# A change to a kernel

A Trainium2 kernel in raw Bass. Each change is traced through the code before it is run; then its result is given, and at the end why.

## The inputs

From the reference program:

~~~python
D_MODEL = 1024
BATCH = 1
SEQ = 1024
DEPTH = 2
CHUNK = 64
HEAD_DIM = 64
N_HEADS_A = 8
N_HEADS_B = 8
N_HEADS_C = 16
N_KV_HEADS_C = 2
LEFT_CHUNKS_A = 8
REL_CLIP = 256
Q_BLOCK = 128
WINDOW_C = 128
WINDOW_CHUNKS_C = WINDOW_C // CHUNK
ROPE_THETA = 10000.0
NORM_EPS = 1e-6
NEG_INF = -1e30
W_A = N_HEADS_A * HEAD_DIM
W_B = N_HEADS_B * HEAD_DIM
W_QC = N_HEADS_C * HEAD_DIM
W_KVC = N_KV_HEADS_C * HEAD_DIM
D_IN_AB = 3 * W_A + 3 * W_B + N_HEADS_B + (W_A + W_B)
D_IN_C = W_QC + 2 * W_KVC + W_QC
kernel_name = "hybrid_chunked_relbias_fox_swa_sink_encoder"
_drawn_inputs = setup_inputs
def setup_inputs(seed: int = 0) -> dict:
    key = jax.random.key(seed)
    ks = jax.random.split(key, 12)
    f32 = jnp.float32
    x = jax.random.normal(ks[0], (BATCH, SEQ, D_MODEL), f32)
    norm_0 = 1.0 + 0.05 * jax.random.normal(ks[1], (D_MODEL,), f32)
    w_in_0 = jax.random.normal(ks[2], (D_MODEL, D_IN_AB), f32) * D_MODEL ** -0.5
    rel_bias_0 = 0.1 * jax.random.normal(ks[3], (N_HEADS_A, 2 * REL_CLIP + 1), f32)
    f_bias_0 = 2.0 + 0.5 * jax.random.normal(ks[4], (N_HEADS_B,), f32)
    w_out_0 = jax.random.normal(ks[5], (W_A + W_B, D_MODEL), f32) * (W_A + W_B) ** -0.5
    norm_1 = 1.0 + 0.05 * jax.random.normal(ks[6], (D_MODEL,), f32)
    w_in_1 = jax.random.normal(ks[7], (D_MODEL, D_IN_C), f32) * D_MODEL ** -0.5
    sinks_1 = 0.5 * jax.random.normal(ks[8], (N_HEADS_C,), f32)
    w_out_1 = jax.random.normal(ks[9], (W_QC, D_MODEL), f32) * W_QC ** -0.5
    norm_f = 1.0 + 0.05 * jax.random.normal(ks[10], (D_MODEL,), f32)
    return {"x": x, "norm_0": norm_0, "w_in_0": w_in_0, "rel_bias_0": rel_bias_0,
            "f_bias_0": f_bias_0, "w_out_0": w_out_0, "norm_1": norm_1,
            "w_in_1": w_in_1, "sinks_1": sinks_1, "w_out_1": w_out_1, "norm_f": norm_f}
def setup_inputs(seed=0):
    import zlib
    import numpy as np
    out = dict(_drawn_inputs(seed))
    spreads = {}
    factors = {'norm_0': 3.143, 'rel_bias_0': 8.0, 'norm_1': 6.322, 'sinks_1': 8.0}
    for name, (base, spread) in spreads.items():
        noise = np.random.default_rng([zlib.crc32(name.encode()), seed]).standard_normal(out[name].shape)
        drawn = base * np.exp(spread * noise) if base else spread * noise
        out[name] = __import__('jax').numpy.asarray(drawn.astype(out[name].dtype))
    for name, factor in factors.items():
        out[name] = (out[name] * factor).astype(out[name].dtype)
    return out
~~~

## The kernel

This version passes the check below. Parts that the changes do not touch are left out, as marked.

~~~python
from contextlib import ExitStack
import concourse.bass as bass
from concourse import mybir
F32 = mybir.dt.float32
F32R = mybir.dt.float32r
ALU = mybir.AluOpType
ACT = mybir.ActivationFunctionType
P = 128
HD = 64
SEQ = 1024
DM = 1024
NT = SEQ // P
NK = DM // P
HALF = SEQ // 2
HEADS = 16
PAIRS = HEADS // 2
# ... lines 17 to 25 left out
HI, LO = 0, 1
TERMS = ((HI, HI), (HI, LO), (LO, HI))
# ... lines 28 to 39 left out
def ended_group(slot):
    if slot in (2, 4, 6, 8):
        return slot // 2 - 1
    return 4 + slot - 9 if slot >= 9 else None
def build_trunk(nc, x, norm_0, w_in_0, rel_bias_0, f_bias_0, w_out_0, norm_1, w_in_1, sinks_1,
                w_out_1, norm_f, c_ident, c_causal, c_window, c_rope, out):
# ... lines 46 to 49 left out
    y_dram = nc.dram_tensor("y_gated", (2, SEQ, DM), F32, kind="Internal").ap()
    x1_dram = nc.dram_tensor("x_mid", (SEQ, DM), F32, kind="Internal").ap()
    ctx = ExitStack()
    with ctx:
# ... lines 54 to 58 left out
        def at(name, shape, dt, offset):
            return nc.alloc_sbuf_tensor_at(name, shape, dt, offset=offset)
# ... lines 61 to 68 left out
        hT0 = at("hT0", [P, 2, NK, SEQ], F32R, R0)
        Wo0 = at("Wo0", [P, 2, NK, DM], F32R, R0)
# ... lines 71 to 73 left out
        SG1 = [at(f"SG1_{b}", [P, NT, P], F32, R0 + 40960 + 4096 * b) for b in range(2)]
        ROPE = at("ROPE", [P, NT, 2, HD], F32, R0 + 49152)
        R1 = R0 + 65536
        xt0 = at("xt0", [P, NT, DM], F32, R1)
        QZ0 = [at(f"QZ0_{b}", [P, 2, SEQ], F32R, R1 + 8192 * b) for b in range(2)]
        KX0 = [at(f"KX0_{b}", [P, 2, 2, SEQ], F32R, R1 + 16384 + 16384 * b) for b in range(2)]
        V0 = [at(f"V0_{b}", [P, NT, 2, P], F32R, R1 + 49152 + 8192 * b) for b in range(2)]
        SG0 = [at(f"SG0_{b}", [P, NT, P], F32, R1 + 65536 + 4096 * b) for b in range(2)]
        hT1 = at("hT1", [P, 2, NK, SEQ], F32R, R1)
        Wo1 = at("Wo1", [P, 2, NK, DM], F32R, R1)
        R2 = R1 + 73728
        Wslot = [at(f"W_{b}", [P, 2, NK, 2 * P], F32R, R2 + 16384 * b) for b in range(2)]
        WoRaw = at("WoRaw", [P, NK, DM], F32, R2)
        yT = [at(f"yT_{b}", [P, 2, NK, P], F32R, R2 + 16384 + 8192 * b) for b in range(2)]
# ... lines 88 to 96 stand in the diff
        HN = at("HN", [P, 2, DM], F32, R5)
        X1 = at("X1", [P, 2, DM], F32, R5)
        R6 = R5 + 8192
        BIAS = at("BIAS", [P, 2, SEQ], F32, R6)
        GB = at("GB", [P, DM], F32, R6)
        HN1 = at("HN1", [P, 2, DM], F32, R6)
        fz = at("fz", [8, SEQ], F32, R4)
        fe = at("fe", [8, SEQ], F32, R4 + 4096)
        fa = at("fa", [8, SEQ], F32, R5)
        fl = at("fl", [8, SEQ], F32, R5 + 4096)
        Wf = at("Wf", [P, NK, 8], F32, R6 + 4096)
        WfR = at("WfR", [P, 2, NK, 8], F32R, R6 + 4096 + 512)
        extrow = at("extrow", [8, EXT], F32, R6 + 4096 + 1024)
        fb = at("fb", [8, 1], F32, R6 + 4096 + 1024 + 4 * EXT)
        R7 = R6 + 8192
        Y = at("Y", [P, NT, P], F32, R7)
        GB1 = at("GB1", [P, DM], F32, R7)
# ... lines 114 to 145 left out
        S = [bank(f"S{i}") for i in range(3)]
# ... lines 147 to 168 left out
        s_raw = sem("raw_weights_loaded")
        s_wh = sem("weights_hi_written")
        s_w = sem("weights_split")
        s_gb = sem("norm_weights_loaded")
# ... lines 173 to 183 left out
        s_proj = sem("projection_group_done")
# ... lines 185 to 197 left out
        s_y = sem("y_written")
        s_ysum = sem("pv_halves_added")
        s_yst = [sem(f"y_tile_stored{i}") for i in range(NT)]
        s_qt = sem("rotated_transposed")
        s_qhi = sem("rotated_hi_written")
        s_qlo = sem("rotated_lo_written")
        s_nsk = sem("sinks_of_pair_ready")
        s_wor = [sem(f"raw_out_weights{i}") for i in range(4)]
        s_wohi = [sem(f"out_weights_hi{k}") for k in range(NK)]
        s_wolo = [sem(f"out_weights_lo{k}") for k in range(NK)]
        s_qr = sem("rope_products")
        s_rope = sem("rotated_ready")
        s_yt = [sem(f"y_tile_loaded{b}") for b in range(2)]
        s_xr = [sem(f"x_tile_loaded{b}") for b in range(2)]
        s_x1st = sem("x1_stored")
        s_mm = sem("out_projection_done")
        s_x1 = sem("x1_ready")
        def load_w(sp, n, blocks):
# ... lines 216 to 229 stand in the diff
        def blocks_of(n):
            if n < 2 * PAIRS:
                p = column_pair(n // 2)
                o = P * p if p < PAIRS_A else 3 * W_A + P * (p - PAIRS_A)
                if n % 2 == 0:
                    return [cols(w_in_0, o), cols(w_in_0, o + W_A)]
                return [cols(w_in_0, o + 2 * W_A), cols(w_in_0, GATE0 + P * p)]
            if n == 2 * PAIRS:
                return [cols(w_in_1, KC), cols(w_in_1, VC)]
            p = column_pair(n - 2 * PAIRS - 1)
            return [cols(w_in_1, P * p), cols(w_in_1, GATE1 + P * p)]
        BLK1 = 2 * PAIRS
        GRP1 = 12 * PAIRS
        CH1 = CHUNKS * PAIRS
        ST1 = 2 * NT * PAIRS
        PER = NK * len(TERMS)
# ... lines 246 to 249 left out
        pe, act, dve, pool, sp = nc.tensor, nc.scalar, nc.vector, nc.gpsimd, nc.sync
# ... lines 251 to 261 left out
        def pe_group0(g, base, blocks, m0, m1):
            for m in range(m0, m1):
                k, (a, b) = m // len(TERMS), TERMS[m % len(TERMS)]
                if m == 0:
                    if g in (0, 4):
                        pe.wait_ge(s_w, blocks + g // 4)
                    wait(pe, s_j, base + g - 1)
                if g < 4:
                    which, half = g % 2, g // 2
                    mm = nc.tensor.matmul(J[g % 2][:], Wslot[0][:, a, k, P * which:P * which + P],
                                          hT0[:, b, k, HALF * half:HALF * half + HALF],
                                          start=(m == 0), stop=(m == PER - 1))
                else:
                    t = g - 4
                    mm = nc.tensor.matmul(J[g % 2][:, 0:2 * P], hT0[:, a, k, P * t:P * t + P],
                                          Wslot[1][:, b, k, :], start=(m == 0), stop=(m == PER - 1))
                if m == PER - 1:
                    mm.then_inc(s_proj, 1)
        def act_group0(g, base, b):
            act.wait_ge(s_proj, base + g + 1)
            if g < 4:
                which, half = g % 2, g // 2
                tok = slice(HALF * half, HALF * half + HALF)
                for h in range(2):
# ... lines 286 to 289 left out
                    else:
                        ins = nc.scalar.activation(KX0[b][own, HI, h, tok], J[g % 2][own, :], ACT.Copy)
                ins.then_inc(s_jhi, 1)
            else:
                nc.scalar.activation(V0[b][:, g - 4, HI, :], J[g % 2][:, 0:P], ACT.Copy, scale=0.5)
                nc.scalar.activation(SG0[b][:, g - 4, :], J[g % 2][:, P:2 * P], ACT.Tanh, scale=0.5)\
                    .then_inc(s_jhi, 1)
        def dve_group0(g, base, b):
            dve.wait_ge(s_jhi, base + g + 1)
            if g < 4:
                which, half = g % 2, g // 2
                tok = slice(HALF * half, HALF * half + HALF)
                for h in range(2):
# ... lines 303 to 308 left out
                    else:
                        ins = nc.vector.tensor_tensor(KX0[b][own, LO, h, tok], J[g % 2][own, :],
                                                      KX0[b][own, HI, h, tok].bitcast(F32), ALU.subtract)
                ins.then_inc(s_j, 1)
            else:
                t = g - 4
                nc.vector.scalar_tensor_tensor(V0[b][:, t, LO, :], J[g % 2][:, 0:P], 0.5,
                                               V0[b][:, t, HI, :].bitcast(F32), ALU.mult, ALU.subtract)
# ... lines 317 to 325 left out
        def sp_bias(q):
            n, h = q // 2, q % 2
            if n % 2 == 0:
                wait(sp, s_bias, n + h)
                sp.dma_start(HK[:], bass.AP(ext_dram.tensor, EXT * (n + h) + CLIP + 1 - P,
                                            [[1, P], [1, 384]])).then_inc(s_hk, 16)
            else:
                wait(sp, s_sdone, CHUNKS // 2 * (q - 1))
                sp.dma_start(BIAS[:, h, :], bass.AP(cum_dram.tensor, SEQ * (n - 1 + h),
# ... lines 335 to 351 left out
        with nc.Block() as block:
# ... lines 353 to 370 left out
            def _(_pool):
# ... lines 372 to 377 left out
                nc.gpsimd.tensor_copy(WfR[:, HI], Wf[:]).then_inc(s_wf, 1)
                pool.wait_ge(s_wf, 1)
                nc.gpsimd.tensor_tensor(WfR[:, LO], Wf[:], WfR[:, HI].bitcast(F32),
# ... lines 381 to 386 left out
            def _(_act):
                act.dma_start(ident[:], c_ident).then_inc(s_const, 16)
                act.dma_start(trif, c_causal).then_inc(s_const, 16)
                act.dma_start(GB[:], bass.AP(norm_0.tensor, norm_0.offset, [[0, P], [1, DM]]))\
# ... lines 391 to 394 left out
                act.dma_start(relc[:], bass.AP(rel_bias_0.tensor, rel_bias_0.offset + 2 * CLIP,
# ... lines 396 to 398 left out
                act.dma_start(sinkc[:], bass.AP(sinks_1.tensor, sinks_1.offset, [[0, P], [1, HEADS]]))\
# ... lines 400 to 409 left out
                def hi(i):
                    for c in range(2):
                        act.wait_ge(s_ht, 2 * i + c + 1)
                        nc.scalar.activation(hT0[:, HI, 4 * c:4 * c + 4, P * i:P * i + P],
# ... lines 414 to 437 left out
            def _(_dve):
                dve.wait_ge(s_const, 48)
                def chain(n):
                    a = slice(TB * n, TB * n + TB)
                    dve.wait_ge(s_square, TB * n + TB)
                    nc.vector.tensor_scalar(var[:, a], ss[:, a], 1.0 / DM, EPS, ALU.mult, ALU.add)\
# ... lines 444 to 450 left out
                def lo(i):
                    for c in range(2):
                        dve.wait_ge(s_hthi, 2 * i + c + 1)
                        nc.vector.tensor_tensor(hT0[:, LO, 4 * c:4 * c + 4, P * i:P * i + P],
                                                T[c][:].rearrange("p (k t) -> p k t", k=4),
                                                hT0[:, HI, 4 * c:4 * c + 4, P * i:P * i + P].bitcast(F32),
# ... lines 457 to 515 left out
        def step_back(n, b, slot, lag, first):
            if slot >= lag:
                return (n, b, slot - lag) if slot - lag < 2 * NT else None
            return None if first else (n - 1, 1 - b, 2 * NT + slot - lag)
        def pe_window0(n, b, first, last):
            def scores(n, b, s):
# ... lines 522 to 526 left out
                for e, (j0, nj) in enumerate(STEPS[kind][s]):
# ... lines 528 to 532 left out
                    for hl in range(2):
                        mm = nc.tensor.matmul(o, q, KX0[b][:, hl, h, P * (k0 + j0):P * (k0 + j0 + nj)],
                                              start=(hl == HI), stop=(hl == LO and not diagonal))
# ... lines 536 to 549 left out
            def times_v(n, b, s):
# ... lines 551 to 554 left out
                for e, (j0, nj) in enumerate(STEPS[kind][s]):
                    c = chunk0(kind, s) + e
                    pe.wait_ge(s_lo, CHUNKS * n + c + 1)
                    for t in range(nj):
                        for pa in range(2):
                            mm = nc.tensor.matmul(PV[:, 0:P], PT[c % 2][:, pa, P * t:P * t + P],
                                                  V0[b][:, k0 + j0 + t, :, HD * h:HD * h + HD],
                                                  start=(j0 + t == 0 and pa == HI),
                                                  stop=(j0 + t == nk - 1 and pa == LO))
                    mm.then_inc(s_pv, 1)
            def project(slot, part):
                if last:
                    return
                if slot < NT:
                    m0 = PER // 4 * (2 * (slot % 2) + part)
                    pe_group0(slot // 2, 12 * (n + 1), 2 * (n + 1) + 1, m0, m0 + PER // 4)
                else:
                    m0 = PER // 2 * part
                    pe_group0(4 + slot - NT, 12 * (n + 1), 2 * (n + 1) + 1, m0, m0 + PER // 2)
            for slot in range(2 * NT + (2 if last else 0)):
                if slot < 2 * NT:
                    scores(n, b, slot)
                    project(slot, 0)
                step = step_back(n, b, slot, 2, first)
                if step:
                    times_v(*step)
                step = step_back(n, b, slot, 1, first)
                if step:
                    transposes(*step)
                if slot < 2 * NT:
                    project(slot, 1)
        def act_window0(n, b, first, last):
# ... lines 587 to 593 left out
            def hi(n, b, s):
                kind = KIND[b]
                for e, (j0, nj) in enumerate(STEPS[kind][s]):
                    c = chunk0(kind, s) + e
                    act.wait_ge(s_tr, CHUNKS * n + c + 1)
                    wait(act, s_pv, CHUNKS * n + c - 1)
                    nc.scalar.activation(PT[c % 2][:, HI, 0:P * nj], T[c % 2][:, 0:P * nj],
                                         ACT.Copy).then_inc(s_hi, 1)
            for slot in range(2 * NT + (2 if last else 0)):
                if slot == 0 and not first:
                    act_group0(11, 12 * n, b)
                if not last and ended_group(slot) is not None:
                    act_group0(ended_group(slot), 12 * (n + 1), 1 - b)
                step = step_back(n, b, slot, 1, first)
                if step and last:
                    hi(*step)
                if slot < 2 * NT:
# ... lines 611 to 618 stand in the diff
        def dve_window0(n, b, first, last):
            def rows(n, b, s):
                kind, h, i = KIND[b], s // NT, s % NT
                nk = key_tiles(kind, i)[1]
                if i == 0:
                    if kind == "A":
                        dve.wait_ge(s_bias, n + h + 1)
                    else:
                        dve.wait_ge(s_ck[h], 8 * n + 8)
                before = chunk0(kind, s - 1) if s >= 2 else \
                    chunk0(KIND[1 - b], 2 * NT + s - 1) - CHUNKS
                wait(dve, s_tr, CHUNKS * n + before)
                b0 = EXT - P * nk if kind == "A" else 0
                for e, (j0, nj) in enumerate(STEPS[kind][s]):
# ... lines 633 to 643 left out
            def lo(n, b, s):
# ... lines 645 to 647 left out
                for e, (j0, nj) in enumerate(STEPS[kind][s]):
                    c = chunk0(kind, s) + e
                    dve.wait_ge(s_hi, CHUNKS * n + c + 1)
                    nc.vector.tensor_tensor(PT[c % 2][:, LO, 0:P * nj], T[c % 2][:, 0:P * nj],
                                            PT[c % 2][:, HI, 0:P * nj].bitcast(F32),
                                            ALU.subtract).then_inc(s_lo, 1)
            def gated(n, b, s):
                kind, h, i = KIND[b], s // NT, s % NT
                st = 2 * NT * n + s
                dve.wait_ge(s_pv, CHUNKS * n + chunk0(kind, s + 1))
                nc.vector.tensor_reduce(ysum[:, 0:HD], PV[:, 0:P].rearrange("p (x d) -> p d x", x=2),
                                        mybir.AxisListType.X, ALU.add).then_inc(s_ysum, 1)
                if h == 0:
                    wait(dve, s_yst[i], 16 * n)
                dve.wait_ge(s_rinv, st + 1)
                dve.wait_ge(s_ysum, st + 1)
                nc.vector.scalar_tensor_tensor(Y[:, i, HD * h:HD * h + HD], ysum[:, 0:HD],
# ... lines 665 to 676 stand in the diff
                    dve_group0(ended_group(slot), 12 * (n + 1), 1 - b)
# ... lines 678 to 687 stand in the diff
        def dve_wo(Wo, k, layer):
            dve.wait_ge(s_wohi[k], layer + 1)
            nc.vector.tensor_tensor(Wo[:, LO, k, :], WoRaw[:, k, :], Wo[:, HI, k, :].bitcast(F32),
                                    ALU.subtract).then_inc(s_wolo[k], 1)
        def pool_wo(Wo, k, layer):
            pool.wait_ge(s_wor[k // 2], 16 * (layer + 1))
            nc.gpsimd.tensor_copy(Wo[:, HI, k, :], WoRaw[:, k, :]).then_inc(s_wohi[k], 1)
            pool.wait_ge(s_wohi[k], layer + 1)
            nc.gpsimd.tensor_tensor(Wo[:, LO, k, :], WoRaw[:, k, :], Wo[:, HI, k, :].bitcast(F32),
                                    ALU.subtract).then_inc(s_wolo[k], 1)
        def sp_wo(w_out, q):
            sp.dma_start(WoRaw[:, 2 * q:2 * q + 2, :],
                         w_out[2 * P * q:2 * P * q + 2 * P, :].rearrange("(k p) n -> p k n", p=P))\
                .then_inc(s_wor[q], 16)
        def rounds(eng, window):
            window(0, 0, True, False)
            window(1, 1, False, False)
            with eng.Fori(1, PAIRS // 2 - 1) as a:
                window(2 * a, 0, False, False)
                window(2 * a + 1, 1, False, False)
            window(PAIRS - 2, 0, False, False)
            window(PAIRS - 1, 1, False, True)
        with nc.Block() as block:
# ... lines 711 to 715 left out
                rounds(act, act_window0)
            @block.vector
            def _(_dve):
                rounds(dve, dve_window0)
            @block.sync
            def _(_sp):
                sp_bias(1)
                for n in range(PAIRS):
                    p = column_pair(n)
                    if 2 * n + 4 < 2 * PAIRS:
                        load_w(sp, 2 * n + 4, blocks_of(2 * n + 4))
                    if n + 1 < PAIRS:
                        sp_bias(2 * n + 2)
# ... lines 729 to 746 stand in the diff
                split_w(pool, 3, 12)
                for n in range(PAIRS):
                    if n % 2 == 1 and n + 1 < PAIRS:
                        pool_bias(2 * n + 2)
                    if 2 * n + 4 < 2 * PAIRS:
                        split_w(pool, 2 * n + 4, 12 * (n + 1) + 4)
                    if n % 2 == 1 and n + 1 < PAIRS:
                        pool_bias(2 * n + 3)
# ... lines 755 to 761 stand in the diff
            last = layer == 1
            with nc.Block() as block:
                @block.tensor
                def _(_pe):
                    def y_transposes(i):
                        pe.wait_ge(s_yt[i % 2], 16 * (4 * layer + i // 2 + 1))
                        for c in range(2):
                            if i >= 1:
                                pe.wait_ge(s_ytlo, b16 + 2 * i - 1 + c)
                            for k in range(4):
                                mm = nc.tensor.transpose(T[c][:, P * k:P * k + P],
                                                         YT[:, i % 2, P * (4 * c + k):P * (4 * c + k) + P],
                                                         ident[:])
                            mm.then_inc(s_ytr, 1)
                    def product(i, c):
# ... lines 777 to 780 left out
                        for k in range(NK):
                            if i == 0 and c == 0:
                                pe.wait_ge(s_wolo[k], layer + 1)
                            for n, (a, b) in enumerate(TERMS):
                                mm = nc.tensor.matmul(J[c][:], yT[i % 2][:, a, k, :],
                                                      Wo[:, b, k, HALF * c:HALF * c + HALF],
                                                      start=(k == 0 and n == 0),
                                                      stop=(k == NK - 1 and n == 2))
# ... lines 789 to 793 left out
                                pe.wait_ge(s_htlo, 16 + 2 * i - 1 + c)
                            for k in range(4):
                                mm = nc.tensor.transpose(S[c][:, P * k:P * k + P],
                                                         HN1[:, i % 2, P * (4 * c + k):P * (4 * c + k) + P],
                                                         ident[:])
                            mm.then_inc(s_ht, 1)
                    for j in range(NT + 2):
                        if j < NT:
                            y_transposes(j)
                        if 1 <= j <= NT:
                            product(j - 1, 0)
                            product(j - 1, 1)
                        if j >= 2 and not last:
                            h_transposes(j - 2)
                @block.scalar
                def _(_act):
                    act.dma_start(GB1[:], bass.AP(w_norm.tensor, w_norm.offset, [[0, P], [1, DM]]))\
                        .then_inc(s_gb, 16)
                    for j in range(NT + 2):
                        if j < NT:
                            if j >= 2:
                                act.wait_ge(s_mm, b16 + 2 * j - 2)
                            for c in range(2):
                                act.wait_ge(s_ytr, b16 + 2 * j + c + 1)
                                nc.scalar.activation(yT[j % 2][:, HI, 4 * c:4 * c + 4, :],
                                                     T[c][:].rearrange("p (k t) -> p k t", k=4),
                                                     ACT.Copy).then_inc(s_ythi, 1)
                        if j >= 2 and not last:
                            i = j - 2
                            for c in range(2):
                                act.wait_ge(s_ht, 16 + 2 * i + c + 1)
                                nc.scalar.activation(hT1[:, HI, 4 * c:4 * c + 4, P * i:P * i + P],
                                                     S[c][:].rearrange("p (k t) -> p k t", k=4),
                                                     ACT.Copy).then_inc(s_hthi, 1)
                        if 1 <= j <= NT:
                            i = j - 1
                            act.wait_ge(s_jo, b16 + 2 * i + 2)
                            if not last:
                                act.dma_start(x1_dram[P * i:P * i + P, :], X1[:, i % 2, :])\
                                    .then_inc(s_st[i % 2], 16)
                            if i >= 2 and last:
                                act.wait_ge(s_ot[i % 2], 16 * (i // 2))
                            nc.scalar.activation(HN1[:, i % 2, :], X1[:, i % 2, :], ACT.Square,
                                                 accum_out=ss[:, i:i + 1]).then_inc(s_square, 1)
                            act.wait_ge(s_var, BATCHES + b8 + i + 1)
                            nc.scalar.activation(sd[:, i:i + 1], var[:, i:i + 1], ACT.Sqrt)\
                                .then_inc(s_sqrt, 1)
                @block.vector
                def _(_dve):
                    dve.wait_ge(s_gb, 16 * (layer + 1))
                    for j in range(NT + 2):
                        if j < NT:
                            for c in range(2):
                                dve.wait_ge(s_ythi, b16 + 2 * j + c + 1)
                                nc.vector.tensor_tensor(yT[j % 2][:, LO, 4 * c:4 * c + 4, :],
                                                        T[c][:].rearrange("p (k t) -> p k t", k=4),
                                                        yT[j % 2][:, HI, 4 * c:4 * c + 4, :].bitcast(F32),
                                                        ALU.subtract).then_inc(s_ytlo, 1)
                        if j >= 2 and not last:
                            i = j - 2
                            for c in range(2):
                                dve.wait_ge(s_hthi, 16 + 2 * i + c + 1)
                                nc.vector.tensor_tensor(hT1[:, LO, 4 * c:4 * c + 4, P * i:P * i + P],
                                                        S[c][:].rearrange("p (k t) -> p k t", k=4),
                                                        hT1[:, HI, 4 * c:4 * c + 4, P * i:P * i + P]
                                                        .bitcast(F32), ALU.subtract).then_inc(s_htlo, 1)
                        if 1 <= j <= NT:
                            i = j - 1
                            dve.wait_ge(s_xr[i % 2], 16 * (4 * layer + i // 2 + 1))
                            if i >= 2 and not last:
                                dve.wait_ge(s_st[i % 2], 16 * (i // 2))
                            for c in range(2):
                                dve.wait_ge(s_mm, b16 + 2 * i + c + 1)
                                nc.vector.tensor_tensor(X1[:, i % 2, HALF * c:HALF * c + HALF], J[c][:],
                                                        XR[:, i % 2, HALF * c:HALF * c + HALF],
                                                        ALU.add).then_inc(s_jo, 1)
                            dve.wait_ge(s_square, 8 + b8 + i + 1)
                            nc.vector.tensor_scalar(var[:, i:i + 1], ss[:, i:i + 1], 1.0 / DM, EPS,
                                                    ALU.mult, ALU.add).then_inc(s_var, 1)
                            dve.wait_ge(s_sqrt, BATCHES + b8 + i + 1)
                            rsqrt_chain(slice(i, i + 1), BATCHES + b8 + i)
                            if i >= 2 and not last:
                                dve.wait_ge(s_ht, 16 + 2 * i - 2)
                            nc.vector.scalar_tensor_tensor(HN1[:, i % 2, :], X1[:, i % 2, :],
                                                           rstd[:, i:i + 1], GB1[:], ALU.mult,
                                                           ALU.mult).then_inc(s_hn, 1)
                @block.sync
                def _(_sp):
# ... lines 882 to 890 stand in the diff
                    loads(0)
                    loads(1)
                    if not last:
                        load_w(sp, BLK1, blocks_of(BLK1))
                    for i in range(2, NT):
                        loads(i)
                    for b in range(2):
                        sp.wait_ge(s_ot[b] if last else s_st[b], 16 * 4)
                @block.gpsimd
                def _(_pool):
                    if not last:
                        split_w(pool, BLK1, GRP1)
                    for i in range(NT if last else 0):
                        pool.wait_ge(s_hn, 16 + i + 1)
                        pool.dma_start(out[P * i:P * i + P, :], HN1[:, i % 2, :]).then_inc(s_ot[i % 2], 16)
        out_phase(0, Wo0, norm_1, x)
        LEAD = 4
        def pe_group1(m, wslot, tile, part):
            for r in range(PER // 2 * part, PER // 2 * (part + 1)):
                k, (a, b) = r // len(TERMS), TERMS[r % len(TERMS)]
                if r == 0:
                    pe.wait_ge(s_j, GRP1 + m - 1)
                mm = nc.tensor.matmul(J[tile % 2][:, 0:2 * P], hT1[:, a, k, P * tile:P * tile + P],
                                      Wslot[wslot][:, b, k, :], start=(r == 0), stop=(r == PER - 1))
                if r == PER - 1:
                    mm.then_inc(s_proj, 1)
# ... lines 917 to 920 left out
        def act_group1(m, tile, b):
            act.wait_ge(s_proj, GRP1 + m + 1)
            if b is None:
                nc.scalar.activation(V1[:, tile, HI, :], J[tile % 2][:, P:2 * P], ACT.Copy, scale=0.5)\
# ... lines 925 to 928 left out
        def act_rotated(m, tile, b):
            act.wait_ge(s_qt, m + 1)
            tok = slice(P * tile, P * tile + P)
            for h in range(2):
                own = slice(HD * h, HD * h + HD)
                if b is None:
                    ins = nc.scalar.activation(KX1[own, HI, h, tok], T[1][own, 0:P], ACT.Copy)
# ... lines 936 to 939 left out
        def dve_group1(m, tile, b):
            dve.wait_ge(s_jhi, GRP1 + m + 1)
# ... lines 942 to 954 left out
            if b is None:
                nc.vector.scalar_tensor_tensor(V1[:, tile, LO, :], J[tile % 2][:, P:2 * P], 0.5,
                                               V1[:, tile, HI, :].bitcast(F32),
# ... lines 958 to 964 left out
        def dve_rotated(m, tile, b):
            dve.wait_ge(s_qhi, m + 1)
            tok = slice(P * tile, P * tile + P)
            for h in range(2):
                own = slice(HD * h, HD * h + HD)
                other = slice(HD - HD * h, P - HD * h)
                if b is None:
                    ins = nc.vector.tensor_tensor(KX1[own, LO, h, tok], T[1][own, 0:P],
                                                  KX1[own, HI, h, tok].bitcast(F32), ALU.subtract)
# ... lines 974 to 978 left out
        LEADIN = NT + LEAD
        def group_of(n, b, s, ago, last):
            q = s + LEAD - ago
            if last and q >= NT:
# ... lines 983 to 986 left out
        def back1(n, b, s, lag, first):
            if s >= lag:
                return (n, b, s - lag) if s - lag < NT else None
            return None if first else (n - 1, 1 - b, NT + s - lag)
        def pe_window1(n, b, first, last):
            def scores(n, b, s):
# ... lines 993 to 995 left out
                for h in range(2):
                    for hl in range(2):
                        mm = nc.tensor.matmul(S[s % 2][:, 2 * P * h:2 * P * h + P * nk],
                                              QZ1[b][:, h, P * s:P * s + P],
                                              KX1[:, hl, b, P * k0:P * (k0 + nk)],
                                              start=(hl == HI), stop=(hl == LO))
# ... lines 1002 to 1013 left out
            def times_v(n, b, s):
# ... lines 1015 to 1017 left out
                for h in range(2):
                    for t in range(nk):
                        for pa in range(2):
                            mm = nc.tensor.matmul(PV[:, P * h:P * h + P],
                                                  PT[s % 2][:, pa, P * (nk * h + t):P * (nk * h + t) + P],
                                                  V1[:, k0 + t, :, HD * b:HD * b + HD],
                                                  start=(t == 0 and pa == HI), stop=(t == nk - 1 and pa == LO))
                mm.then_inc(s_pv, 1)
            for s in range(NT + (2 if last else 0)):
                group = group_of(n, b, s, 0, last)
                if s < NT:
                    scores(n, b, s)
                if group:
                    m, tile, buf = group
                    if tile == 0:
                        pe.wait_ge(s_w, BLK1 + 2 + n + s // LEAD)
                    pe_group1(m, 1 - buf, tile, 0)
                step = back1(n, b, s, 1, first)
                if step:
                    transposes(*step)
                if group:
                    pe_group1(m, 1 - buf, tile, 1)
                step = back1(n, b, s, 2, first)
                if step:
                    times_v(*step)
                group = group_of(n, b, s, 1, last)
                if group:
                    pe_rotated(group[0], group[1])
        def act_window1(n, b, first, last):
# ... lines 1047 to 1054 left out
            def hi(n, b, s):
# ... lines 1056 to 1058 left out
                nc.scalar.activation(PT[s % 2][:, HI, 0:2 * P * nk], T[0][:, 0:2 * P * nk],
                                     ACT.Copy).then_inc(s_hi, 1)
            for s in range(NT + (2 if last else 0)):
                group = group_of(n, b, s, 1, last)
                if group:
                    act_group1(*group)
                group = group_of(n, b, s, 2, last)
# ... lines 1066 to 1069 left out
                step = back1(n, b, s, 1, first)
                if step:
                    hi(*step)
        def dve_window1(n, b, first, last):
            def rows(n, b, s):
                nk = key_tiles("C", s)[1]
                if s == 0:
                    p = n + 7 * b
                    nc.vector.tensor_scalar(nsink[:, b, :], sinkc[:, bass.ds(p, 2)], -1.0, None, ALU.mult)\
# ... lines 1079 to 1094 left out
            def lo(n, b, s):
# ... lines 1096 to 1100 left out
                nc.vector.tensor_tensor(PT[s % 2][:, LO, 0:2 * P * nk], T[0][:, 0:2 * P * nk],
                                        PT[s % 2][:, HI, 0:2 * P * nk].bitcast(F32),
# ... lines 1103 to 1105 left out
            def gated(n, b, s):
                st = ST1 + NT * n + s
                dve.wait_ge(s_pv, CH1 + NT * n + s + 1)
                nc.vector.tensor_reduce(ysum[:].rearrange("p (h d) -> p h d", h=2),
                                        PV[:, 0:2 * P].rearrange("p (h x d) -> p h d x", h=2, x=2),
                                        mybir.AxisListType.X, ALU.add).then_inc(s_ysum, 1)
                dve.wait_ge(s_yst[s], 16 * (PAIRS + n))
                dve.wait_ge(s_rinv, st + 1)
                dve.wait_ge(s_ysum, st + 1)
                for h in range(2):
                    ins = nc.vector.scalar_tensor_tensor(Y[:, s, HD * h:HD * h + HD],
                                                         ysum[:, HD * h:HD * h + HD],
                                                         rinv[:, s % 4, h:h + 1],
                                                         SG1[b][:, s, HD * h:HD * h + HD],
                                                         ALU.mult, ALU.mult)
                ins.then_inc(s_y, 1)
            for s in range(NT + (3 if last else 0)):
                group = group_of(n, b, s, 1, last)
# ... lines 1124 to 1127 left out
                group = group_of(n, b, s, 2, last)
                if group:
                    dve_rotated(*group)
                step = back1(n, b, s, 3, first)
                if step:
                    gated(*step)
                step = back1(n, b, s, 1, first)
                if step:
                    lo(*step)
        with nc.Block() as block:
            @block.tensor
            def _(_pe):
                pe.wait_ge(s_w, BLK1 + 1)
                for v in range(LEADIN):
                    if v == NT:
                        pe.wait_ge(s_w, BLK1 + 2)
                    for part in range(2):
                        pe_group1(v, v // NT, v % NT, part)
                    if v >= 1:
                        pe_rotated(v - 1, (v - 1) % NT)
                pe.wait_ge(s_kdup, 32 * PAIRS + 32)
                rounds(pe, pe_window1)
            @block.scalar
            def _(_act):
                act.dma_start(ROPE[:], c_rope.rearrange("(t p) c d -> p t c d", p=P)).then_inc(s_rope_c, 16)
                act.dma_start(WM, c_window).then_inc(s_rope_c, 16)
                for v in range(LEADIN):
                    if v >= 1:
                        act_group1(*lead_group(v - 1))
                    if v >= 2:
# ... lines 1158 to 1164 stand in the diff
                dve.wait_ge(s_rope_c, 32)
                for v in range(LEADIN):
                    if v >= 1:
                        dve_group1(*lead_group(v - 1))
# ... lines 1169 to 1175 stand in the diff
                load_w(sp, BLK1 + 1, blocks_of(BLK1 + 1))
                load_w(sp, BLK1 + 2, blocks_of(BLK1 + 2))
                sp.wait_ge(s_qlo, NT)
                sp.dma_start(KX1[HD:P, :, 0, :].bitcast(F32), KX1[0:HD, :, 0, :].bitcast(F32))\
                    .then_inc(s_kdup, 16)
                sp.dma_start(KX1[0:HD, :, 1, :].bitcast(F32), KX1[HD:P, :, 1, :].bitcast(F32))\
                    .then_inc(s_kdup, 16)
                for n in range(PAIRS):
                    p = column_pair(n)
                    if n + 2 < PAIRS:
# ... lines 1186 to 1205 stand in the diff
        "w_out_1", "norm_f"]
def constants(np):
    causal = np.where(np.arange(P)[None, :] > np.arange(P)[:, None], BIG, 0.0).astype(np.float32)
    window = np.zeros((P, 2 * P), np.float32)
    window[:HD, :HD] = BIG
    window[:HD, 3 * HD:] = BIG
    window[HD:, :2 * HD] = BIG
    half = HD // 2
    inv = np.float32(10000.0) ** (-np.arange(half, dtype=np.float32) / np.float32(half))
    ang = np.arange(SEQ, dtype=np.float32)[:, None] * inv[None, :]
    cos, sin = np.cos(ang), np.sin(ang)
    rope = np.stack([np.concatenate([cos, cos], 1), np.concatenate([-sin, sin], 1)], 1).astype(np.float32)
    return {"c_ident": np.eye(P, dtype=np.float32), "c_causal": causal, "c_window": window, "c_rope": rope}
def kernel(**inputs):
# ... lines 1220 to 1229 left out
    out = nc.dram_tensor("out", (1, SEQ, DM), F32, kind="ExternalOutput").ap()
# ... lines 1231 to 1233 left out
~~~

## The check

Each version is built for the chip and then run in the instruction-level simulator with its race detector on. The run must end, and the outputs must be finite and agree with the reference within bounds. A version can fail by a data race, a semaphore race, a deadlock, NaN or inf, wrong values, a read of memory that it has not written, or a refusal by the build. The simulator fills memory that was never written with NaN and refuses most reads of bytes that still belong to an earlier tile.

## Change 1, to the kernel above

~~~diff
--- before.py
+++ after.py
@@ -88,9 +88,10 @@
         XR = at("XR", [P, 2, DM], F32, R1 + 65536)
         R3 = R2 + 32768
         raw = at("raw", [P, NK, 2 * P], F32, R3)
+        YT = at("YT", [P, 2, DM], F32, R3)
         R4 = R3 + 8192
         L = at("L", [P, 2, SEQ], F32, R4)
-        YT = at("YT", [P, 2, DM], F32, R4)
+        raw_kv = at("raw_kv", [P, NK, 2 * P], F32, R4)
         junk = at("junk", [P, DM], F32, R4)
         R5 = R4 + 8192
         PT = [at(f"PT_{b}", [P, 2, 512], F32R, R5 + 4096 * b) for b in range(2)]
@@ -216,14 +217,16 @@
             if n >= 1:
                 sp.wait_ge(s_w, n)
             for b, src in enumerate(blocks):
-                sp.dma_start(raw[:, :, P * b:P * b + P], src).then_inc(s_raw, 16)
+                stage = raw_kv if n == BLK1 else raw
+                sp.dma_start(stage[:, :, P * b:P * b + P], src).then_inc(s_raw, 16)
         def split_w(pool, n, need):
             pool.wait_ge(s_raw, 32 * (n + 1))
             if need is not None:
                 pool.wait_ge(s_proj, need)
-            nc.gpsimd.tensor_copy(Wslot[n % 2][:, HI], raw[:]).then_inc(s_wh, 1)
+            stage = raw_kv if n == BLK1 else raw
+            nc.gpsimd.tensor_copy(Wslot[n % 2][:, HI], stage[:]).then_inc(s_wh, 1)
             pool.wait_ge(s_wh, n + 1)
-            nc.gpsimd.tensor_tensor(Wslot[n % 2][:, LO], raw[:], Wslot[n % 2][:, HI].bitcast(F32),
+            nc.gpsimd.tensor_tensor(Wslot[n % 2][:, LO], stage[:], Wslot[n % 2][:, HI].bitcast(F32),
                                     ALU.subtract).then_inc(s_w, 1)
         def cols(w, c):
             return w[:, c:c + P].rearrange("(k p) c -> p k c", p=P)
@@ -611,8 +614,8 @@
                     exps(n, b, slot)
                 if step and not last:
                     hi(*step)
-                if last and slot % 3 == 2 and slot // 3 < len(WO_WINDOW):
-                    act_wo(Wo0, WO_WINDOW[slot // 3], 0)
+                if last and 0 <= slot - WO0_SLOT < len(WO0_OTHERS):
+                    act_wo(Wo0, WO0_OTHERS[slot - WO0_SLOT], 0)
         def dve_holds_wait(n):
             if not isinstance(n, int):
                 nc.vector.memset(held[:], 0.0)
@@ -665,12 +668,15 @@
                                                rinv[:, s % 4, 0:1],
                                                SG0[b][:, i, HD * h:HD * h + HD],
                                                ALU.mult, ALU.mult).then_inc(s_y, 1)
-            for slot in range(2 * NT + (3 if last else 0)):
+            for slot in range(2 * NT + (2 if last else 0)):
                 step = step_back(n, b, slot, 3, first)
-                if step:
+                if step and (slot == 0 or not last):
                     gated(*step)
                 if slot < 2 * NT:
                     rows(n, b, slot)
+                step = step_back(n, b, slot, 2, first)
+                if step and last:
+                    gated(*step)
                 if slot == 0 and not first:
                     dve_group0(11, 12 * n, b)
                 if not last and ended_group(slot) is not None:
@@ -678,10 +684,14 @@
                 step = step_back(n, b, slot, 1, first)
                 if step:
                     lo(*step)
-                if last and slot % 3 == 2 and slot // 3 < len(WO_WINDOW):
-                    dve_wo(Wo0, WO_WINDOW[slot // 3], 0)
-        WO_POOL = (0, 2, 4, 6)
-        WO_WINDOW = (1, 3, 5, 7)
+                if last and 0 <= slot - WO0_SLOT - 1 < len(WO0_OTHERS):
+                    dve_wo(Wo0, WO0_OTHERS[slot - WO0_SLOT - 1], 0)
+        def load_y(layer, i):
+            sp.wait_ge(s_yst[i], 16 * PAIRS * (layer + 1))
+            sp.dma_start(YT[:, i % 2, :], y_dram[layer, P * i:P * i + P, :]).then_inc(s_yt[i % 2], 16)
+        WO0_POOL, WO0_OTHERS = (0, 1, 2, 3, 4), (5, 6, 7)
+        WO1_POOL, WO1_OTHERS = (4, 5), (6, 7, 0, 1, 2, 3)
+        WO0_SLOT = NT
         def act_wo(Wo, k, layer):
             act.wait_ge(s_wor[k // 2], 16 * (layer + 1))
             nc.scalar.activation(Wo[:, HI, k, :], WoRaw[:, k, :], ACT.Copy).then_inc(s_wohi[k], 1)
@@ -729,18 +739,23 @@
                         sp_dup0(n + 1)
                     if 2 * n + 5 < 2 * PAIRS:
                         load_w(sp, 2 * n + 5, blocks_of(2 * n + 5))
+                    if n == PAIRS - 2:
+                        sp.wait_ge(s_proj, GRP1 - 8)
+                        sp_wo(w_out_0, 0)
+                        sp_wo(w_out_0, 1)
                     if n == PAIRS - 1:
                         sp.wait_ge(s_proj, GRP1)
-                        for q in range(4):
-                            sp_wo(w_out_0, q)
+                        sp_wo(w_out_0, 2)
+                        sp_wo(w_out_0, 3)
+                        sp.wait_ge(s_w, BLK1)
                     for i in range(NT):
+                        if n == PAIRS - 1 and i in (3, 4):
+                            load_y(0, i - 3)
                         sp.wait_ge(s_y, 2 * NT * n + NT + i + 1)
                         sp.dma_start(y_dram[0, P * i:P * i + P, P * p:P * p + P], Y[:, i, :])\
                             .then_inc(s_yst[i], 16)
                     if n + 1 < PAIRS:
                         sp_bias(2 * n + 3)
-                for i in range(NT):
-                    sp.wait_ge(s_yst[i], 16 * PAIRS)
             @block.gpsimd
             def _(_pool):
                 pool_bias(1)
@@ -755,7 +770,7 @@
                     if 2 * n + 5 < 2 * PAIRS:
                         split_w(pool, 2 * n + 5, 12 * (n + 1) + 12)
                 pool.wait_ge(s_proj, GRP1)
-                for k in WO_POOL:
+                for k in WO0_POOL:
                     pool_wo(Wo0, k, 0)
         def out_phase(layer, Wo, w_norm, residual):
             b16, b8 = 16 * layer, 8 * layer
@@ -882,9 +897,7 @@
                     def loads(i):
                         if i >= 2:
                             sp.wait_ge(s_ytr, b16 + 2 * i - 2)
-                        sp.dma_start(YT[:, i % 2, :], y_dram[layer, P * i:P * i + P, :])\
-                            .then_inc(s_yt[i % 2], 16)
-                        if i >= 2:
+                            load_y(layer, i)
                             sp.wait_ge(s_jo, b16 + 2 * i - 2)
                         sp.dma_start(XR[:, i % 2, :], residual[P * i:P * i + P, :])\
                             .then_inc(s_xr[i % 2], 16)
@@ -1158,7 +1171,7 @@
                         act_rotated(*lead_group(v - 2))
                 rounds(act, act_window1)
                 act.wait_ge(s_proj, GRP1 + NT * (PAIRS + 1))
-                for k in WO_WINDOW:
+                for k in WO1_OTHERS:
                     act_wo(Wo1, k, 1)
             @block.vector
             def _(_dve):
@@ -1169,7 +1182,7 @@
                     if v >= 2:
                         dve_rotated(*lead_group(v - 2))
                 rounds(dve, dve_window1)
-                for k in WO_WINDOW:
+                for k in WO1_OTHERS:
                     dve_wo(Wo1, k, 1)
             @block.sync
             def _(_sp):
@@ -1186,20 +1199,25 @@
                         load_w(sp, BLK1 + 3 + n, blocks_of(BLK1 + 3 + n))
                     if n == PAIRS - 1:
                         sp.wait_ge(s_proj, GRP1 + NT * (PAIRS + 1))
-                        for q in range(4):
-                            sp_wo(w_out_1, q)
+                        sp_wo(w_out_1, 0)
+                        sp_wo(w_out_1, 1)
+                        sp.wait_ge(s_w, BLK1 + 1 + PAIRS)
                     for i in range(NT):
+                        if n == PAIRS - 1 and i in (3, 4):
+                            load_y(1, i - 3)
+                        if n == PAIRS - 2 and i == LEAD:
+                            sp.wait_ge(s_proj, GRP1 + NT * PAIRS)
+                            sp_wo(w_out_1, 2)
+                            sp_wo(w_out_1, 3)
                         sp.wait_ge(s_y, ST1 + NT * n + i + 1)
                         sp.dma_start(y_dram[1, P * i:P * i + P, P * p:P * p + P], Y[:, i, :])\
                             .then_inc(s_yst[i], 16)
-                for i in range(NT):
-                    sp.wait_ge(s_yst[i], 2 * 16 * PAIRS)
             @block.gpsimd
             def _(_pool):
                 for n in range(PAIRS):
                     split_w(pool, BLK1 + 1 + n, GRP1 + NT * n)
                 pool.wait_ge(s_proj, GRP1 + NT * (PAIRS + 1))
-                for k in WO_POOL:
+                for k in WO1_POOL:
                     pool_wo(Wo1, k, 1)
         out_phase(1, Wo1, norm_f, x1_dram)
 _INS = ["x", "norm_0", "w_in_0", "rel_bias_0", "f_bias_0", "w_out_0", "norm_1", "w_in_1", "sinks_1",
~~~

### Trace

1. Hunks in order.
 - YT moves from R4 to R3, over `raw`. A new `raw_kv` goes at R4, over L and junk.
 - `load_w` and `split_w` use `raw_kv` for block BLK1 = 16.
 - `act_wo` in the last layer-0 window moves to slots 8 to 10, for k = 5, 6, 7.
 - DVE in that window gates at lag 2 and `dve_wo` moves to slots 9 to 11. `load_y` and new k lists appear.
 - SP in layer 0 loads w_out quarters 0 and 1 at n = 6 and quarters 2 and 3 at n = 7. It calls `load_y` at i = 3 and 4, and the final eight `s_yst` waits go.
 - Pool takes k = 0..4. `loads` keeps only XR for i < 2.
 - Layer 1 gets the same treatment with other lists; its final `s_yst` waits go too.

2. Sizes. `raw` is 8·256·4 = 8192 bytes and YT is 2·1024·4 = 8192 bytes, so both fit R3..R4. `raw_kv` is 8192 bytes and ends at R5. No region grows.

3. Does the YT load overwrite `raw` before its last reader? In layer 0 SP runs `sp.wait_ge(s_w, BLK1)`, which is 16. Blocks 0..15 each add one on the LO `tensor_tensor`, which itself waits on `s_wh`, so both reads of block 15 are over. In layer 1 the wait is 16+1+8 = 25, and splits 16..24 bring the count to 25. Block 16 uses `raw_kv` in the out phase, so it does not touch YT there. Those waits cover `raw`.

4. `raw_kv` over L: the BLK1 load is issued in the out-phase block, after the window block's engines have finished with L. The Pool split reads it after `s_raw` reaches 32·17 = 544, because block 16 adds the 33rd and 34th 16. Write precedes read under the same name.

5. WoRaw against Wslot. WoRaw k = 0..3 covers R2..R2+16384, which is Wslot[0]; k = 4..7 covers Wslot[1].
 - Layer 0: pair 7's groups are 84..95. Groups 84..87 read Wslot[0], and `s_proj >= GRP1 - 8` = 88 counts them. Groups 88..95 read Wslot[1], and 96 counts those.
 - Layer 1: KV is block 16, slot 0. Pair 6 is block 23, slot 1, groups m = 56..63, ending at 96+64 = 160 = `GRP1 + NT * PAIRS`. Pair 7 is block 24, slot 0, ending at 168. Quarters 2 and 3 wait for 160, quarters 0 and 1 for 168.
 Each overwritten slot has finished its last matmul.

6. Wo0 lies over hT0, which group 95 still reads. Pool waits `s_proj` GRP1. ACT waits only `s_wor[k // 2]`, but k = 5, 6, 7 belong to quarters 2 and 3, whose DMAs SP issues after 96. Early quarters 0 and 1 go only to Pool. In layer 1 both ACT and Pool wait for 168 before writing over hT1. Each k is converted once per layer, so `s_wohi` and `s_wolo` counts hold.

7. DVE at lag 2, last window.
 - Slot 0 gates (6,13) by lag 3, then rows(0), then (6,14). Slot 1 gates (6,15), slot 2 gates (7,0), slot 17 gates (7,15). Each step occurs once, in order, so `s_y` ends at 128.
 - Can gated(s−2) in slot s wait for ever? PE issues times_v(s−2) in its slot s, needing lo(s−2) from DVE slot s−1, already issued. scores(s) comes first on PE; rows(s) precedes the gated on DVE.
 - The waits and the `rinv` writer in the omitted lines cannot be read; nothing printed forms a cycle.

8. SP progress. At n = 6 the wait for 88 ends at PE slot 7 of window 6, before the h = 1 results that SP stores. At n = 7, 96 has passed by the end of window 6. In layer 1, n = 6, i = 4, the wait for 160 ends at PE slot 3 of window 6; it depends on n = 4 stores already issued. `load_y(0,0)` at i = 3 waits `s_yst[0]` = 128, and that eighth store was issued at i = 0. No cycle shows.

9. YT counts. Tiles 0 and 1 are loaded early; tiles 2..7 in `loads`, after `s_ytr`. Each parity receives four increments per layer, matching `16 * (4 * layer + i // 2 + 1)`. `load_y` also waits for all eight stores of its tile, so y_dram reads are ordered.

10. What else did the removed `sp.wait_ge(s_yst[i], 16 * PAIRS)` order? The stores read the SBUF tensor Y as well as writing y_dram. Y is `[P, NT, P]` F32 at R7, 4096 bytes; `GB1 = at("GB1", [P, DM], F32, R7)` is the same 4096 bytes. The first ACT instruction of the out phase is `act.dma_start(GB1[:], ...)`, with no wait before it.
 Run by hand: at n = 7, i = 7, SP waits `s_y` 128, issues the store of `Y[:, 7, :]`, and leaves the block. The block's end can bring engines together, but a DMA runs on after its issuer has moved on. The Trainium skill's DMA engine page says only the full completion semaphore shows that a DMA is done, and that nothing orders DMAs across the 16 engines. The waits on `s_yst[2..7]` now sit in `load_y` on SP, in parallel with ACT, and do not gate it.
 So the GB1 write covers bytes 3584..4095 of each partition while store 7 may still read them, and likewise tiles 2..6. Tiles 0 and 1 are safe: SP waited for their `s_yst` before leaving.

11. Could another line close it? DVE waits `s_gb`, which follows the GB1 write. The next `s_yst` waits in DVE are in layer 1's windows. Neither precedes the ACT DMA. Layer 1 repeats the hazard: its final waits go, and `out_phase(1, ...)` writes GB1 over Y again. Whether the end of a block itself waits for outstanding DMAs is not printed; the former explicit drains, and those kept on `s_st` and `s_ot`, suggest it does not.

12. Weighing: weight staging, counts and the lag change hold on the printed lines. The first fault to be met is at the start of the layer-0 out phase: the GB1 load writes Y's bytes with nothing ordering it after the last Y stores. Forecast: a data race, reported before any wrong value from corrupted y tiles would be compared.

Verdict before the run: it fails with a data race (chance of passing: 20 in 100).

### Result

The version failed with a data race.

~~~text
RaceCondition: Single-core race (core 0)
WRITE(GB1_96) without proper synchronization with prior op READ(Y_95) that updates y_tile_stored2 to 128, but this WRITE only waited on y_tile_stored2 >= 112. Both are SDMA packets (numbered per (queue, engine) ring, over the whole run, in the order their producers registered them): prior is packets on HWDGE queue of SP (qSPDynamicHW) engines 0,1,2,3,4,5,6,7,8,9,10,11,12,13,14,15 (#136 on engine 0); current is packets on HWDGE queue of Activation (qActDynamicHW) engines 0,1,2,3,4,5,6,7,8,9,10,11,12,13,14,15 (#8 on engine 0): different DMA queues, and nothing but a waited semaphore orders packe [cut]
Prior Instruction I-8113 :  SP DMACopy wait:S[y_written]>=123 out=[dt.float32@y_gated_set+263040:[[1024, 128], [1, 128]]] in=[dt.float32@Y_95_set+256:[[1024, 128], [1, 128]]] queue=qSPDynamicHW mode=Copy oob_is_err=True cce_op=AluOpType.bypass single_packet=False ant_dge_precooked=True  update:S[y_tile_stored2]+=16
Current Instruction I-8899 : ACT DMACopy out=[dt.float32@GB1_96_set:[[1024, 128], [1, 1024]]] in=[dt.float32@in_norm_1_set:[[0, 128], [1, 1024]]] queue=qActDynamicHW mode=Copy oob_is_err=True cce_op=AluOpType.bypass single_packet=False ant_dge_precooked=True  update:S[norm_weights_loaded]+=16
~~~

## Trying a fix

Step 10 found it: GB1_96's write by I-8899 on ACT overlaps Y_95's read by SP's store I-8113. The message's y_tile_stored2 needs 128; only 112 is waited. ACT must wait for the Y stores before its GB1 load, in both layers.

~~~diff
--- before.py
+++ after.py
@@ -823,4 +823,6 @@
                 @block.scalar
                 def _(_act):
+                    for i in range(NT):
+                        act.wait_ge(s_yst[i], 16 * PAIRS * (layer + 1))
                     act.dma_start(GB1[:], bass.AP(w_norm.tensor, w_norm.offset, [[0, P], [1, DM]]))\
                         .then_inc(s_gb, 16)
~~~

The counts are 128 in layer 0 and 256 in layer 1, reached by eight stores per tile and layer, all issued before the block, so the waits end and the GB1 load follows every read of Y. Early YT loads stay. No increment or space changes. The remaining risk is a second fault later in the run, such as in layer 1's early w_out loads or left-out lines, which the first run may not have reached. Chance of passing: 88 in 100.

The patched version passed the check.

The run confirms that ACT's eight waits close the overlap, in layer 0 and, through the shared line, in layer 1; the patched version was not run on a chip. It cures the fault. The waits for tiles 0 and 1 repeat what SP had already waited for. ACT's first `yT` copies now queue behind the last Y stores, an overlap given up. Restoring SP's closing loops would also cure it, undoing that part of the change.

## Why change 1 failed

Between a DMA on SP's queue and one on ACT's, nothing but a waited semaphore orders one DMA's reads of SBUF before the other's writes, as the message says for this pair; the Trainium skill's DMA engines page adds that the wait must be for the full completion count. Before the change, SP's closing `s_yst` loops, ahead of each block's end, protected the norm-weight load. Without them a chip could, depending on timing, store norm weights as y values.

The trace in hindsight. The forecast was right. Step 10 decided it: it asked what else the removed waits had ordered and excluded tiles 0 and 1, which fits the tile reported. Step 7 left unread lines open, and the layer 1 slot named in step 8 leans on the partly printed `group_of`. Step 11 left open whether a block's end waits for outstanding DMAs; for this store of SP's the result settles it for the checker, which did not count the store as complete. The second site in step 11, layer 1's `GB1` load, was not reached by the first message; the patched version guards it with the same lines, at 256. Step 12's finding that the staging, counts and lag change hold agrees with the passing run.

To carry over. When a change removes final waits on DMA stores, look for every later write to the SBUF bytes those stores read, including writes under another name at the same offset and from another queue. Waits kept for the DRAM side on one engine do not hold back a DMA issued by another, unless something orders that DMA after them, as the end of the block did here for tiles 0 and 1.
